# A change to a kernel

A Trainium2 kernel in raw Bass. Each change is traced through the code before it is run; then its result is given, and at the end why.

## The inputs

From the reference program:

~~~python
D_MODEL = 1024
BATCH = 1
SEQ = 512
DEPTH = 2
MIX_WIDTH = D_MODEL
A_HEADS = 4
A_HEAD_DIM = MIX_WIDTH // 2 // A_HEADS
A_WIDTH = A_HEADS * A_HEAD_DIM
B_HEADS = 4
B_HEAD_DIM = MIX_WIDTH // 2 // B_HEADS
B_WIDTH = B_HEADS * B_HEAD_DIM
IN_AB = A_WIDTH + 2 * B_WIDTH
CONV_WIDTH = 31
POOL_WINDOWS = (2, 4, 8, 16)
C_GROUPS = len(POOL_WINDOWS)
C_GROUP_DIM = D_MODEL // C_GROUPS
D_FF = int(math.ceil((8 * D_MODEL / 3) / 256) * 256)
N_EVEN = (DEPTH + 1) // 2
N_ODD = DEPTH // 2
RMS_EPS = 1e-6
LN_EPS = 1e-5
GRID_W = 64
CTX_LEN = 256
N_MIXERS = 2
BLOCK = 128
WINDOW = 128
HEAD_DIM = 64
A_HEADS_2 = D_MODEL // HEAD_DIM
A_KV_HEADS = max(1, A_HEADS_2 // 8)
B_HEADS_2 = D_MODEL // (2 * HEAD_DIM)
D_FF_2 = 4 * D_MODEL
N_MOD = 6
ROPE_BASE = 10000.0
SUBLN_EPS = 1e-5
NEG_INF = -1e30
DEEPNORM_ALPHA = (2 * DEPTH) ** 0.25
DEEPNORM_BETA = (8 * DEPTH) ** -0.25
N_A_LAYERS = (DEPTH + 1) // 2
N_B_LAYERS = DEPTH // 2
_drawn_inputs = setup_inputs
def setup_inputs(seed=0):
    out = dict(first_inputs(seed))
    for name, value in second_inputs(seed + 1).items():
        if name != "x":
            out[name + "_2"] = value
    return out
def setup_inputs(seed=0):
    import zlib
    import numpy as np
    out = dict(_drawn_inputs(seed))
    spreads = {}
    factors = {'conv_b': 3.7,
     'conv_ln_b': 7.282,
     'ctx_2': 3.409,
     'b_ada_2': 3.13,
     'a_wq_2': 5.403,
     'a_wk_2': 5.316,
     'a_sink_2': 8.0,
     'b_lq1_2': 64.0,
     'b_lk1_2': 64.0,
     'b_lq2_2': 8.0,
     'b_lk2_2': 64.0,
     'b_subln_g_2': 8.0}
    for name, (base, spread) in spreads.items():
        noise = np.random.default_rng([zlib.crc32(name.encode()), seed]).standard_normal(out[name].shape)
        drawn = base * np.exp(spread * noise) if base else spread * noise
        out[name] = __import__('jax').numpy.asarray(drawn.astype(out[name].dtype))
    for name, factor in factors.items():
        out[name] = (out[name] * factor).astype(out[name].dtype)
    return out
~~~

## The kernel

This version passes the check below. Parts that the changes do not touch are left out, as marked.

~~~python
import math
from contextlib import ExitStack
import numpy as np
import concourse.bass as bass
import concourse.mybir as mybir
F32 = mybir.dt.float32
F32R = mybir.dt.float32r
BF16 = mybir.dt.bfloat16
ALU = mybir.AluOpType
ACT = mybir.ActivationFunctionType
AX_X = mybir.AxisListType.X
P = 128
D = 1024
KT = D // P
T = 512
C = 256
TT = T + C
BLK = 2048
HALF = BLK // 2
RING = 3
QT = T // P
NTT = TT // P
DH = 64
# ... lines 24 to 29 left out
D_FF = 2816
FF_IT = D_FF // 256
D_FF2 = 4096
ML_IT = D_FF2 // 256
# ... lines 34 to 39 stand in the diff
LAM_INIT = 0.8 - 0.6 * math.exp(-0.3)
SCALE = DH ** -0.5
NEG = -1e30
SUB_SCALE = 2.0 ** -40
# ... lines 44 to 48 left out
LEAD = 3
# ... lines 50 to 52 left out
X_ONLY = [(0, T)]
X_CTX = [(0, T), (T, C)]
PASSES = {"l1": [(0, 1)], "l2": [(0,), (1,)], "l3": [(0,)], "n5": [(0, 1)]}
B_WIN = 0
B_WOUT = B_WIN + 6
FF_BLOCKS = 5 * FF_IT + 2
B_FF = [B_WOUT + 4, B_WOUT + 4 + FF_BLOCKS + 1]
B_POOL = B_FF[0] + FF_BLOCKS
# ... lines 61 to 69 left out
B_ML = [B_ML0, B_ML1]
# ... lines 71 to 81 left out
def build(nc, ins, out):
    ctx = ExitStack()
    with ctx:
# ... lines 85 to 87 left out
        def share(signal, phases):
            before = 0
            for phase, n in phases.items():
                shared[f"{phase}_{signal}"] = (signal, before)
                before += n
        with_ctx = ["l1", "l2"]
        norms = ["n1", "n2", "n3", "n4", "n5", "l1", "l2", "l3", "l4"]
        tiles = {n: KT for n in norms}
        share("sq", tiles)
# ... lines 97 to 103 stand in the diff
        share("mu", {n: 1 for n in norms[5:]})
        share("d", {"l1": 2 * KT, "l2": 2 * KT, "l3": KT, "l4": KT})
# ... lines 106 to 112 stand in the diff
                shared[f"{phase}_up"] = (f"{kind}_up", (2 if kind == "ff" else 1) * steps * n)
                shared[f"{phase}_down"] = (f"{kind}_down", (KT - 2) * steps * n)
                shared[f"{phase}_dfree"] = (f"{kind}_dfree", (KT * steps + 8) * n)
        for n in range(2):
            shared[f"ff{n}_ada"] = ("ada", ADA_PAIRS * n)
            shared[f"ff{n}_sel"] = ("ada_sel", ADA_PAIRS * n)
            shared[f"ff{n}_arow"] = ("ada_row", 2 * ADA_PAIRS * n)
        sems = {}
        def sem(name):
            name = shared.get(name, (name, 0))[0]
            if name not in sems:
                sems[name] = ctx.enter_context(nc.semaphore(name))
# ... lines 125 to 130 stand in the diff
        Ahi = sb("Ahi", [P, KT, TT], F32R)
        Ahi_at = nc.sbuf_base - 4 * KT * TT
        Alo = sb("Alo", [P, KT, TT], F32R)
        whi = sb("whi", [P, RING, BLK], F32R)
        raw = sb("raw", [P, RING, BLK])
        wlo = nc.alloc_sbuf_tensor_at("wlo", [P, RING, BLK], F32R, offset=nc.sbuf_base - 4 * RING * BLK)
        tmp = sb("tmp", [P, 4, TT])
        std = sb("std", [P, TT])
        std_r = nc.alloc_sbuf_tensor_at("std_r", [P, TT], F32R, offset=nc.sbuf_base - 4 * TT)
        rstd = sb("rstd", [P, TT])
# ... lines 141 to 143 left out
        ones = sb("ones", [P, P])
        epsr = sb("epsr", [P, 3])
        modT = sb("modT", [P, 2, N_MOD * KT, 2])
# ... lines 147 to 156 left out
        ARENA = 16128
# ... lines 158 to 171 left out
        c4 = nc.alloc_sbuf_tensor_at("c4", [P, KT, P], F32R, offset=arena_at + 4 * (ARENA - KT * P))
# ... lines 173 to 187 left out
        arow, at = carve(at, 2, 256)
        arow = arow[0:4]
# ... lines 190 to 224 left out
        ps = ctx.enter_context(nc.psum_tensor("ps", [P, 8, 512], F32))
# ... lines 226 to 232 left out
        def v(name, i, n=1):
            a = _cols[name][0] + i
            return vec[:, a:a + n]
# ... lines 236 to 271 left out
        def _(pool):
            def split(s, half, loaded, nth):
                part = slice(half * HALF, (half + 1) * HALF)
# ... lines 275 to 278 left out
                pool.tensor_tensor(wlo[:, s, part], raw[:, s, part], whi[:, s, part], ALU.subtract).then_inc(sem("w_split"), 1)
# ... lines 280 to 285 left out
            pool.wait_ge(*when("w_split", 2 * RING * -(-B_POOL // RING)))
            for k in range(6):
                pool.wait_ge(*when("pool_hi", k + 1))
                pool.tensor_tensor(Alo[:, k, 0:T], tmp[:, k % 4, 0:T], Ahi[:, k, 0:T], ALU.subtract).then_inc(sem("pool_lo"), 1)
            split_rings(-(-B_POOL // RING), -(-B_WOA // RING))
            with pool.Fori(0, 2) as g:
                for u in range(N_UNITS):
# ... lines 293 to 296 left out
                    pool.tensor_scalar(prob, prob, sm[:, u % 8, 2:3], 1.0, ALU.mult, ALU.mult).then_inc(sem("pA"), 1)
            def norm_residual(name, use, cols):
                width = sum(n for _, n in cols)
                pool.wait_ge(*when(f"{name}_m", len(cols) * KT))
                for i in range(KT + 1):
                    if i < KT:
                        pool.tensor_tensor(X[:, i, 0:width], X[:, i, 0:width], rstd[:, 0:width], ALU.mult).then_inc(sem(f"{name}_y"), 1)
                    if i >= 1:
                        pool.wait_ge(*when(f"{name}_y", i))
                        pool.tensor_scalar(X[:, i - 1, 0:width], X[:, i - 1, 0:width], rg[:, use, i - 1:i], rb[:, use, i - 1:i], ALU.mult,
                                           ALU.add).then_inc(sem(f"{name}_res"), 1)
# ... lines 308 to 318 left out
        def _(pe):
            def product(dst, cols, b, off, rhs, k, kn):
                mm = None
                for w, part in ((whi, 0), (whi, 1), (wlo, 0)):
                    for c, (c0, n) in enumerate(cols):
                        mm = pe.matmul(dst[c], w[:, b % RING, off:off + P], rhs(k, part, c0, n),
                                       start=(k == 0 and w is whi and part == 0), stop=(k == kn - 1 and w is wlo))
                return mm
            def a_rhs(k, part, c0, n):
# ... lines 328 to 334 stand in the diff
                    for n, (b, at) in enumerate(blocks):
                        if k % 4 == 0:
                            pe.wait_ge(*when("w_split", 2 * b + (k // 4 + 1)))
                        for j in range(2):
                            mm = product(dsts[2 * n + j], cols, at, k * 256 + j * P, a_rhs, k, KT)
                            if j == 0 and k == KT - 1:
# ... lines 341 to 348 stand in the diff
                    for c, (c0, n) in enumerate(cols):
                        mm = pe.matmul(ps[:, bank + c, 0:n], ones[:, :], src(k)[:, c0:c0 + n],
                                       start=(k == 0), stop=(k == KT - 1))
                    mm.then_inc(sem(name), 1)
            def squares(k):
                return tmp[:, k % 4, :]
            def rms(name, bank=0):
                column_sums(f"{name}_sum", bank, X_ONLY, squares, f"{name}_sq")
            def layernorm(name, cols, x_ready, x_before, bank=0):
                for k in range(KT):
                    pe.wait_ge(*when(x_ready, x_before + k + 1))
                    for c, (c0, n) in enumerate(cols):
                        mm = pe.matmul(ps[:, bank + c, 0:n], ones[:, :], X[:, k, c0:c0 + n],
                                       start=(k == 0), stop=(k == KT - 1))
                mm.then_inc(sem(f"{name}_mu"), 1)
# ... lines 364 to 370 stand in the diff
                for i in ((0, 2, 3) if ready else range(4)):
# ... lines 372 to 378 stand in the diff
            win = [(B_WIN + i, B_WIN + i) for i in range(6)]
            banks = [[ps[:, j, :]] for j in range(8)]
            columns("win_done", win[0:2], X_ONLY, banks[0:4], "n1_out")
            columns("win_done", win[2:3], X_ONLY, banks[4:6])
            columns("win_done", win[3:4], X_ONLY, banks[6:8])
            pe.wait_ge(*when("u", 2))
            columns("win_done", win[4:5], X_ONLY, banks[0:2])
            columns("win_done", win[5:6], X_ONLY, banks[2:4])
# ... lines 387 to 412 left out
            for h in range(4):
                pe.wait_ge(*when("conv", h + 1))
                pe.matmul(ps[:, 4 + h, :], ones[:, :], conv[:, h, :], start=True, stop=True).then_inc(sem("cmu"), 1)
            for h in range(4):
                pe.wait_ge(*when("csq", h + 1))
                if h == 0:
# ... lines 419 to 438 stand in the diff
                if m % 4 == 0:
                    pe.wait_ge(*when("w_split", 2 * b + (m // 4 + 1)))
                pe.wait_ge(*when(f"{name}_dfree", 8 * i + (m + 9 - slots)))
                dst = [ps[:, 4 + len(cols) * (m % slots) + c, 0:n] for c, (_, n) in enumerate(cols)]
# ... lines 443 to 464 stand in the diff
                    down(i, b + 4, at + 4, s)
                with pe.Fori(0, FF_IT // 3) as p:
                    for s in range(3):
                        at = B0 + 4 + 5 * s
                        step(3 * p + s, 15 * p + at, at, s)
                for i in range(FF_IT // 3 * 3, FF_IT - 1):
                    b = B0 + 4 + 5 * i
                    step(i, b, b, i % 3)
                i = FF_IT - 1
                b = B0 + 4 + 5 * i
                pe.wait_ge(*when(f"{name}_ada", i + 1))
                for e in range(2):
# ... lines 477 to 485 stand in the diff
                    pe.wait_ge(*when("w_split", 2 * B_POOL + g // 2 + 1))
                pe.wait_ge(*(when("pool_lo", 2 * g + 2) if g < 3 else when("pool_last", 2)))
                for m in range(2):
                    j = 2 * g + m
                    for k in range(2):
# ... lines 491 to 498 stand in the diff
            for k in range(KT):
                mm = product([ps[:, 0, :], ps[:, 1, 0:C]], X_CTX, B_KV + 1, k * 256, a_rhs, k, KT)
            mm.then_inc(sem("w_used"), 2)
# ... lines 502 to 506 left out
            dense("qA", B_WQA, X_CTX, None)
            def window_scores(u, g, e, h, n):
                q = qs[4 * e + h][:, n * P:(n + 1) * P]
                mid = 2 * (u % 2) * 512 + 512
                first, last = window(n)
# ... lines 512 to 553 left out
            with pe.Fori(0, 2) as g:
                pe.wait_ge(*when("ks", g + 1))
                for u in range(N_UNITS + LEAD + 3):
# ... lines 557 to 565 left out
                    four, part = divmod(u - LEAD - 4, 4)
# ... lines 567 to 571 left out
            def mlp(l, name, cols, ready):
                B0 = B_ML[l]
                slots = 4 // len(cols)
                dsts = [[ps[:, j * len(cols) + c, 0:n] for c, (_, n) in enumerate(cols)] for j in range(2)]
# ... lines 576 to 679 left out
        def _(act):
            def copy(dst, src, scale=1.0):
                return act.activation(dst, src, ACT.Copy, scale=scale)
            def norm_squares(name, src, ready, before, each, width):
                for k in range(KT):
                    if ready == "x":
                        act.wait_ge(*when(f"x{k // 4}", 16))
                    else:
                        act.wait_ge(*when(ready, before + each * (k + 1)))
                    if k >= 4:
                        act.wait_ge(*when(f"{name}_sum", k - 3))
                    act.activation(tmp[:, k % 4, 0:width], src[:, k, 0:width], ACT.Square).then_inc(sem(f"{name}_sq"), 1)
            def norm_std(name, bank, cols, eps):
                act.wait_ge(*when(f"{name}_sum", KT))
                for c, (c0, n) in enumerate(cols):
                    act.activation(std[:, c0:c0 + n], ps[:, bank + c, 0:n], ACT.Sqrt, scale=1.0 / D,
                                   bias=epsr[:, eps:eps + 1]).then_inc(sem(f"{name}_std"), 1)
            def split_hi(name, src, ready, each, width):
                for k in range(KT):
                    act.wait_ge(*when(ready, each * (k + 1)))
# ... lines 700 to 705 stand in the diff
                if split:
                    split_hi(name, normed, f"{name}_y", 1, T)
            def split_hi_modulated(name, use, cols):
                for nth, part in enumerate(PASSES[name]):
                    for k in range(KT):
                        act.wait_ge(*when(f"{name}_m", len(part) * (nth * KT + k + 1)))
                        for c in part:
                            c0, n = cols[c]
                            mm = act.activation(Ahi[:, k, c0:c0 + n], tmp[:, k % 4, c0:c0 + n], ACT.Identity,
                                                bias=s2[:, use, k, c:c + 1])
                        mm.then_inc(sem(f"{name}_hi"), 1)
# ... lines 717 to 731 left out
            for t, j in enumerate((2, 3, 6, 7)):
                if j % 2:
                    act.wait_ge(*block_used(B_WIN + j // 2))
                else:
                    act.wait_ge(*when("win_done", j // 2 + 1))
                act.activation(tmp[:, t, 0:T], ps[:, j, :], ACT.Sigmoid).then_inc(sem("sig"), 1)
            act.wait_ge(*when("csm_done", 1))
            for c in range(2):
                copy(csm[:, :, c * P:(c + 1) * P], ps[:, 4 + c, :].rearrange("p (h e) -> p h e", h=HEADS_A)).then_inc(sem("csm"), 1)
            for h in range(HEADS_A):
                j = 8 + h
                if j % 2:
                    act.wait_ge(*block_used(B_WIN + j // 2))
                else:
                    act.wait_ge(*when("win_done", j // 2 + 1))
                copy(pf[:, h, :], ps[:, h, :]).then_inc(sem("pf"), 1)
            def fourier_mid(h):
# ... lines 749 to 752 left out
                copy(zz[:, h % 2, :], psf[:, zb:zb + 1024]).then_inc(sem("z"), 1)
            def fourier_out(h):
                act.wait_ge(*when("y_done", h + 1))
                copy(Ahi[:, h, 0:T], ps[:, h, :]).then_inc(sem("mix_hi"), 1)
# ... lines 757 to 763 left out
            act.activation(csil[:, :, :], v("c", 0, 2 * KT).rearrange("p (k s) -> p k s", s=2), ACT.Silu).then_inc(sem("csil"), 1)
            act.wait_ge(*when("csil", 1))
            act.wait_ge(*when("c4", 1))
            copy(c4[:, :, 0:2], csil[:, :, :]).then_inc(sem("c4"), 1)
            for h in range(4):
                act.wait_ge(*when("cd", h + 1))
                act.activation(tmp[:, h, 0:T], conv[:, h, :], ACT.Square).then_inc(sem("csq"), 1)
            for h in range(4):
                act.wait_ge(*when("cvar", h + 1))
                act.activation(pf[:, h, :], ps[:, h, :], ACT.Sqrt, scale=1.0 / P, bias=epsr[:, 1:2]).then_inc(sem("cstd"), 1)
            for h in range(4):
                act.wait_ge(*when("cy", h + 1))
                act.activation(tmp[:, h, 0:T], conv[:, h, :], ACT.Silu, bias=v("conv_ln_b", h)).then_inc(sem("csilu"), 1)
# ... lines 777 to 801 stand in the diff
                        step(3 * p + s + 1, 15 * p + (B0 + 4 + 5 * s), (s + 1) % 3, False)
# ... lines 803 to 820 stand in the diff
                for q in range(4):
                    mm = copy(swap[32 * q:32 * q + 32, slot, :], src[32 * (q ^ 1):32 * (q ^ 1) + 32, :], scale)
                return mm
            act.wait_ge(*when("tables", 16 * 5))
            copy(maskb[:, 0, :], ident[:, :]).then_inc(sem("maskb"), 1)
            copy(maskb[:, 1:3, :], masks).then_inc(sem("maskb"), 1)
            for j in range(2):
                if j:
                    act.wait_ge(*block_used(B_KV))
                else:
                    act.wait_ge(*when("kvA_done", 1))
                bank = 4 + 2 * j
                copy(kd[:, j, T:TT], ps[:, bank + 1, 0:C])
                swap_halves(swapA, j, ps[:, bank, :], 1.0).then_inc(sem("kvA_swap"), 1)
            act.wait_ge(*block_used(B_KV + 1))
            copy(vT[:, 0:T], ps[:, 0, :])
            copy(vT[:, T:TT], ps[:, 1, 0:C]).then_inc(sem("kvA_evac"), 1)
            for j in range(8):
                if j % 2:
                    act.wait_ge(*block_used(B_WQA + j // 2))
                else:
                    act.wait_ge(*when("qA_done", j // 2 + 1))
                bank = 2 * (j % 4)
# ... lines 844 to 848 left out
                swap_halves(swapA, j % 2, ps[:, bank, :], SCALE).then_inc(sem("qA_swap"), 1)
            act.sem_inc(sem("ptA"), 2)
            act.sem_inc(sem("sA_free"), 2)
            with act.Fori(0, 2) as g:
                def take_query(e, h):
                    half = slice(DH * (h % 2), DH * (h % 2) + DH)
                    copy(qs[4 * e + h][half], O[half, bass.ds(4 * g + (2 * e + h // 2), 1), :].rearrange("p a t -> p (a t)")).then_inc(sem("qs_hi"), 1)
                act.wait_ge(*when("kvA_evac", 2))
                copy(kh[:, :], kd[:, bass.ds(g, 1), :].rearrange("p a t -> p (a t)")).then_inc(sem("ks_hi"), 1)
# ... lines 858 to 894 left out
            def mlp(l, name, cols):
                B0 = B_ML[l]
# ... lines 897 to 999 left out
        def _(dve):
# ... lines 1001 to 1003 left out
            def norm_rstd(name, n_std, width):
                dve.wait_ge(*when(f"{name}_std", n_std))
                dve.reciprocal(rstd[:, 0:width], std[:, 0:width]).then_inc(sem(f"{name}_rstd"), 1)
                dve.wait_ge(*when(f"{name}_rstd", 1))
# ... lines 1008 to 1010 left out
            def rms(name, g):
                norm_rstd(name, 1, T)
                for k in range(KT + 1):
                    if k < KT:
                        scaled(name, k, g, tmp[:, k % 4, 0:T]).then_inc(sem(f"{name}_y"), 1)
                    if k >= 1:
                        split_lo(f"{name}_out", f"{name}_hi", k - 1, tmp[:, (k - 1) % 4, 0:T], T)
# ... lines 1018 to 1054 left out
            dve.memset(c4[:, :, :].bitcast(F32), 0.0).then_inc(sem("c4"), 1)
            dve.wait_ge(*when("vec", 16))
            pairs = v("lq1", 0, 4 * DH).rearrange("p (i s d) -> p i s d", i=2, s=2)
            products = rstd[:, T:T + 2 * DH].rearrange("p (i d) -> p i d", i=2)
            dve.tensor_tensor(products, pairs[:, :, 0], pairs[:, :, 1], ALU.mult).then_inc(sem("lam"), 1)
            dve.wait_ge(*when("lam", 1))
            dve.tensor_reduce(lamt[:, 0:2], products, AX_X, ALU.add).then_inc(sem("lam"), 1)
            rms("n1", ("mix_g", 0))
            dve.wait_ge(*when("lam", 3))
            dve.tensor_tensor(lamt[:, 4:5], lamt[:, 2:3], lamt[:, 3:4], ALU.subtract).then_inc(sem("lam"), 1)
            dve.wait_ge(*when("lam", 4))
            dve.tensor_scalar(lamt[:, 5:6], lamt[:, 4:5], LAM_INIT, -1.0, ALU.add, ALU.mult).then_inc(sem("lam"), 1)
            dve.tensor_scalar(lamt[:, 6:7], v("subln_g", 0), 1.0 - LAM_INIT, SUB_SCALE, ALU.mult, ALU.mult).then_inc(sem("lam"), 1)
            dve.wait_ge(*when("upad", 1))
            w = _cols["conv_w"][0]
            for first in (0, 2):
                pair = (first, first + 1)
                for t in pair:
                    dve.wait_ge(*when("sig", t + 1))
                    dve.tensor_tensor(upad[:, t, PADC:PADC + T], ps[:, 2 * first + t % 2, :], tmp[:, t, 0:T],
                                      ALU.mult).then_inc(sem("u"), 1)
                dve.wait_ge(*when("u", first + 2))
                for t in pair:
                    dve.tensor_scalar(conv[:, t, :], upad[:, t, 0:T], vec[:, w + t * TAPS:w + t * TAPS + 1], v("conv_b", t),
                                      ALU.mult, ALU.add).then_inc(sem("tap"), 1)
                taps = first * (TAPS - 1)
                with dve.Fori(1, TAPS - 1) as tap:
                    for t in pair:
                        dve.wait_ge(*when("tap", 2 * tap + (taps + t - first - 1)))
                        dve.scalar_tensor_tensor(out=conv[:, t, :], in0=upad[:, t, bass.ds(tap, T)],
                                                 scalar=vec[:, bass.ds(tap + (w + t * TAPS), 1)], in1=conv[:, t, :],
                                                 op0=ALU.mult, op1=ALU.add).then_inc(sem("tap"), 1)
                for t in pair:
                    last = w + t * TAPS + TAPS - 1
                    dve.wait_ge(*when("tap", taps + 2 * (TAPS - 1) + t - first - 1))
                    dve.scalar_tensor_tensor(out=conv[:, t, :], in0=upad[:, t, TAPS - 1:TAPS - 1 + T], scalar=vec[:, last:last + 1],
                                             in1=conv[:, t, :], op0=ALU.mult, op1=ALU.add).then_inc(sem("conv"), 1)
            for h in range(HEADS_A):
                split_lo("mix_out", "mix_hi", h, ps[:, h, :], T)
            dve.wait_ge(*when("c4", 2))
            dve.tensor_tensor(c4[:, :, 2:4], csil[:, :, :], c4[:, :, 0:2], ALU.subtract).then_inc(sem("c4"), 1)
            for h in range(4):
                dve.wait_ge(*when("cmu", h + 1))
                dve.scalar_tensor_tensor(out=conv[:, h, :], in0=ps[:, 4 + h, :], scalar=-1.0 / P, in1=conv[:, h, :],
                                         op0=ALU.mult, op1=ALU.add).then_inc(sem("cd"), 1)
            for h in range(4):
                dve.wait_ge(*when("cstd", h + 1))
                dve.reciprocal(pf[:, h, :], pf[:, h, :]).then_inc(sem("crstd"), 1)
                dve.wait_ge(*when("crstd", h + 1))
                dve.wait_ge(*when("cd", h + 1))
                dve.scalar_tensor_tensor(out=conv[:, h, :], in0=conv[:, h, :], scalar=v("conv_ln_g", h), in1=pf[:, h, :],
# ... lines 1106 to 1134 stand in the diff
                                      ALU.subtract).then_inc(sem(f"{name}_h"), 1)
                def add_down(i, b_d, m):
                    if m % 4 == 3:
                        dve.wait_ge(*when("w_used", 2 * b_d + (m // 4 + 1)))
                    else:
                        dve.wait_ge(*when(f"{name}_down", 6 * i + (m - m // 4 + 1)))
                    dve.wait_ge(*when(f"{name}_dfree", 8 * i + m + 1))
# ... lines 1142 to 1156 stand in the diff
                    for s in range(3):
                        step(3 * p + s, 15 * p + (B0 + 4 + 5 * s), (s + 1) % 3)
                for i in range(FF_IT // 3 * 3, FF_IT - 1):
                    step(i, B0 + 4 + 5 * i, (i + 1) % 3)
# ... lines 1161 to 1168 stand in the diff
            dve.wait_ge(*when("icnt", 16))
            n_win = 0
            for g in range(4):
                for k in (2 * g, 2 * g + 1):
                    scaled("n3", k, ("mix_g", KT), hp[:, k, PADP:PADP + T]).then_inc(sem("hp"), 1)
# ... lines 1174 to 1177 left out
                for d in range(g + 1):
                    dst = (pa, pb)[d % 2]
# ... lines 1180 to 1182 left out
                    dve.tensor_tensor(dst[:, :, 0:width], src[:, :, 0:width], src[:, :, 1 << d:(1 << d) + width],
                                      ALU.add).then_inc(sem("win"), 1)
# ... lines 1185 to 1189 left out
                for m in range(2):
                    dve.tensor_tensor(other[:, m, 0:T], src[:, m, start:start + T], icnt[:, g, :], ALU.mult).then_inc(sem("win"), 1)
                n_win += 2
                dve.wait_ge(*when("win", n_win))
                if g >= 2:
                    dve.wait_ge(*when("pool_lo", 2 * g - 2))
                dve.tensor_tensor(tmp[:, 2 * (g % 2):2 * (g % 2) + 2, 0:T], other[:, :, 0:T],
                                  hp[:, 2 * g:2 * g + 2, PADP:PADP + T], ALU.subtract).then_inc(sem("pool_y"), 1)
# ... lines 1198 to 1212 stand in the diff
                    (1, 3, ("ln1_g", KT), ("ln1_b", KT))]
            for use, (layer, shift, gain, bias) in enumerate(uses):
                sc = modT[:, layer, (shift + 1) * KT:(shift + 2) * KT, :]
                dve.tensor_scalar(s1[:, use, :, :], sc, 1.0, None, ALU.add).then_inc(sem("mods"), 1)
                dve.tensor_scalar(rg[:, use, :], v(*gain, KT), ALPHA, None, ALU.mult).then_inc(sem("mods"), 1)
                if bias:
                    dve.tensor_scalar(rb[:, use, :], v(*bias, KT), ALPHA, None, ALU.mult).then_inc(sem("mods"), 1)
                else:
                    dve.tensor_copy(s2[:, use, :, :], modT[:, layer, shift * KT:(shift + 1) * KT, :]).then_inc(sem("mods"), 1)
            dve.wait_ge(*when("mods", 12))
            for use, (layer, shift, gain, bias) in enumerate(uses[1:], 1):
                for src in range(2):
                    dve.tensor_tensor(s2[:, use, :, src], s1[:, use, :, src], v(*bias, KT), ALU.mult).then_inc(sem("mods"), 1)
            dve.wait_ge(*when("mods", 18))
            for use, (layer, shift, gain, bias) in enumerate(uses):
                if bias:
                    dve.tensor_tensor(s2[:, use, :, :], s2[:, use, :, :], modT[:, layer, shift * KT:(shift + 1) * KT, :],
                                      ALU.add).then_inc(sem("mods"), 1)
                for src in range(2 if bias else 1):
                    dve.tensor_tensor(s1[:, use, :, src], s1[:, use, :, src], v(*gain, KT), ALU.mult).then_inc(sem("mods"), 1)
            dve.wait_ge(*when("mods", 28))
            dve.wait_ge(*when("tables", 16 * 5))
            norm_rstd("n5", 1, T)
            for k in range(KT + 1):
                if k < KT:
                    modulated("n5", 0, k, 0, 0, 0, T)
                    dve.tensor_scalar(tmp[:, k % 4, T:TT], X[:, k, T:TT], s1[:, 0, k, 1:2], None, ALU.mult).then_inc(sem("n5_m"), 1)
# ... lines 1240 to 1242 left out
            for k in range(KT):
                dve.tensor_scalar(X[:, k, T:TT], X[:, k, T:TT], ALPHA, None, ALU.mult)
                dve.scalar_tensor_tensor(out=X[:, k, 0:T], in0=X[:, k, 0:T], scalar=rg[:, 0, k:k + 1], in1=rstd[:, 0:T],
                                         op0=ALU.mult, op1=ALU.mult).then_inc(sem("n5_res"), 1)
            def rotate(dst, src, scale, half, plain_sem, rot_sem, out_sem):
                dve.scalar_tensor_tensor(out=dst, in0=src, scalar=scale, in1=cosq, op0=ALU.mult,
                                         op1=ALU.mult).then_inc(sem(plain_sem[0]), 1)
                dve.tensor_tensor(half, half, sinq, ALU.mult).then_inc(sem(rot_sem[0]), 1)
                dve.wait_ge(*when(plain_sem[0], plain_sem[1]))
                dve.wait_ge(*when(rot_sem[0], rot_sem[1]))
                dve.tensor_tensor(dst, dst, half, ALU.add).then_inc(sem(out_sem), 1)
# ... lines 1254 to 1267 left out
            with dve.Fori(0, 2) as g:
# ... lines 1269 to 1288 left out
                for u in range(N_UNITS + LEAD + 4):
# ... lines 1290 to 1303 left out
                    four, part = divmod(u - LEAD - 7, 4)
# ... lines 1305 to 1319 left out
            def mlp(l, name, cols):
                B0 = B_ML[l]
                width = sum(n for _, n in cols)
                dve.sem_inc(sem(f"{name}_dfree"), 8)
                def hidden(i, j, first=False):
                    dve.wait_ge(*when(f"{name}_relu", 2 * i + j + 1))
                    if not first:
                        dve.wait_ge(*when(f"{name}_h", 2 * i + j - 1))
                    r = tmp[:, 2 + j, 0:width]
                    dve.tensor_tensor(tmp[:, j, 0:width], r, r, ALU.mult).then_inc(sem(f"{name}_mul"), 1)
# ... lines 1330 to 1366 left out
            with dve.Fori(0, 4) as st:
# ... lines 1368 to 1373 left out
                def query_lo(m):
                    dve.wait_ge(*when("qkB_hi", 4 * st + m + 1))
                    for t in range(2):
                        rows = slice(DH * t, DH * t + DH)
# ... lines 1378 to 1382 left out
                def key_lo(m):
                    dve.wait_ge(*when("qkB_hi", 4 * st + 3 + m))
                    for t in range(2):
                        rows, other = slice(DH * t, DH * t + DH), slice(DH - DH * t, 2 * DH - DH * t)
# ... lines 1387 to 1463 left out
def constants():
# ... lines 1465 to 1471 left out
    both = np.stack([np.cos(ang), -np.sin(ang)])
# ... lines 1473 to 1490 left out
def stream(a):
    blocks = []
# ... lines 1493 to 1495 left out
    for f in range(2):
        ada = by_inputs(a["w_ada_2"][f])
        gate, up, down = by_inputs(a["ffn_w_gate"][f]), by_inputs(a["ffn_w_up"][f]), by_hidden(a["ffn_w_down"][f])
# ... lines 1499 to 1553 left out
~~~

## The check

Each version is built for the chip and then run in the instruction-level simulator with its race detector on. The run must end, and the outputs must be finite and agree with the reference within bounds. A version can fail by a data race, a semaphore race, a deadlock, NaN or inf, wrong values, a read of memory that it has not written, or a refusal by the build. The simulator fills memory that was never written with NaN and refuses most reads of bytes that still belong to an earlier tile. The race detector takes semaphore waits and drains, with what follows from them, as order. Queue order serves between TensorE's matmuls and transposes, except in the row-tile case below; on another engine it does not order a compute instruction's write after an earlier compute instruction's read, whatever the distance. It also counts as data races, when nothing orders them, two engines on one PSUM bank and 32-partition quadrant, reads included; two matmuls from different row tiles of one tiling mode into one bank and quadrant; and two Pool instructions in which different Q7 cores both read or both write the same 16 partitions, the cores being counted from each operand's start partition. A wait on an engine's compute instruction covers its earlier compute instructions. Most reads of SBUF or PSUM bytes last written under another tensor's name are refused, padding included.

## Change 1, to the kernel above

~~~diff
--- before.py
+++ after.py
@@ -34,6 +34,7 @@
 N_MOD = 6
 ADA_PAIRS = N_MOD * D // 512
 RMS_EPS = 1e-6
+SUM_LAG = 2
 LN_EPS = 1e-5
 N_SMALL = 3
 ALPHA = 4.0 ** 0.25
@@ -97,7 +98,7 @@
         share("sum", tiles)
         share("std", {n: 2 if n in with_ctx else 1 for n in norms})
         share("rstd", {n: 1 for n in norms})
-        share("y", {n: KT for n in norms if n not in ("n3", "n5")})
+        share("y", {n: KT for n in norms if n not in ("n2", "n3", "n4", "n5")})
         for signal in ("hi", "out"):
             share(signal, {n: 2 * KT if n == "l2" else KT for n in norms if n not in ("n3", "l4")})
         share("m", {"n5": 2 * KT, "l1": 2 * KT, "l2": 2 * KT, "l3": KT})
@@ -106,7 +107,7 @@
         share("res", {"n5": KT, "l1": KT, "l2": KT, "l3": KT, "l4": KT})
         for kind, steps in (("ff", FF_IT), ("ml", ML_IT)):
             pair = (kind + "0", kind + "1")
-            for signal in ("silu" if kind == "ff" else "relu", "mul", "hi", "h"):
+            for signal in ("silu" if kind == "ff" else "relu", "mul", "hi", "h", *(("gate", "lin") if kind == "ff" else ())):
                 for n, phase in enumerate(pair):
                     shared[f"{phase}_{signal}"] = (f"{kind}_{signal}", 2 * steps * n)
             for n, phase in enumerate(pair):
@@ -125,6 +126,10 @@
             return sems[name]
         def when(name, count):
             return sem(name), count + shared.get(name, (name, 0))[1]
+        def read_by(k):
+            if k % 4 == 3:
+                return when("w_used", 2 * (B_WOUT + 3) + k // 4 + 1)
+            return when("wout_read", k + 1 - k // 4)
         def block_used(b):
             return when("w_used", 2 * b + 2)
         X = sb("X", [P, KT, TT])
@@ -328,7 +333,7 @@
                 return (Ahi, Alo)[part][:, k, c0:c0 + n]
             def h_rhs(slot):
                 return lambda k, part, c0, n: (hhi, hlo)[part][:, slot, k, c0:c0 + n]
-            def columns(name, blocks, cols, dsts, ready=None):
+            def columns(name, blocks, cols, dsts, ready=None, sums=None, read=None):
                 for k in range(KT):
                     if ready:
                         pe.wait_ge(*when(ready, k + 1))
@@ -341,8 +346,15 @@
                                 mm.then_inc(sem(name), 1)
                             if j == 1 and k == 3 and n == 0:
                                 mm.then_inc(sem("w_used"), 1)
+                            if j == 1 and k % 4 != 3 and read:
+                                mm.then_inc(sem(read), 1)
                             if j == 1 and k == KT - 1:
                                 mm.then_inc(sem("w_used"), 2 if n else 1)
+                    if sums and k >= SUM_LAG:
+                        sums(k - SUM_LAG)
+                if sums:
+                    for k in range(KT - SUM_LAG, KT):
+                        sums(k)
             def column_sums(name, bank, cols, src, src_ready):
                 for k in range(KT):
                     pe.wait_ge(*when(src_ready, k + 1))
@@ -364,7 +376,7 @@
                 column_sums(f"{name}_sum", bank + 2, cols, squares, f"{name}_sq")
             def done(mm, name, ends_block):
                 mm.then_inc(sem("w_used" if ends_block else name), 2 if ends_block else 1)
-            def dense(name, b0, cols, ready, first_two=True):
+            def dense(name, b0, cols, ready, read=None):
                 slots = 8 // len(cols)
                 dst = [[ps[:, (j % slots) * len(cols) + c, 0:n] for c, (_, n) in enumerate(cols)] for j in range(8)]
                 blocks = [(b0 + i, b0 + i) for i in range(4)]
@@ -372,7 +384,8 @@
                     both = bool(ready) and i == 0
                     if 2 * i + 2 > slots:
                         pe.wait_ge(*when(f"{name}_evac", 2 * i + 2 - slots))
-                    columns(f"{name}_done", blocks[i:i + 1 + both], cols, dst[2 * i:], ready if both else None)
+                    columns(f"{name}_done", blocks[i:i + 1 + both], cols, dst[2 * i:], ready if both else None,
+                            read=read if i == 3 else None)
             pe.wait_ge(*when("setup", 1))
             rms("n1")
             pe.wait_ge(*when("n1_std", 1))
@@ -419,20 +432,20 @@
                     pe.wait_ge(*when("mix_out", 4))
                 pe.matmul(ps[:, h, :], ones[:, :], tmp[:, h, 0:T], start=True, stop=True).then_inc(sem("cvar"), 1)
             pe.wait_ge(*when("cstd", 4))
-            dense("wout", B_WOUT, X_ONLY, "mix_out")
-            def ada(b, slot, e):
+            dense("wout", B_WOUT, X_ONLY, "mix_out", "wout_read")
+            def ada(b, slot, e, bank=6):
                 for k in range(KT):
                     if k % 4 == 0:
                         pe.wait_ge(*when("w_split", 2 * b + (k // 4 + 1)))
                     for w in (whi, wlo):
-                        mm = pe.matmul(ps[:, 6 + e, 0:256], c4[:, k, :], w[:, slot, k * 256:(k + 1) * 256],
+                        mm = pe.matmul(ps[:, bank + e, 0:256], c4[:, k, :], w[:, slot, k * 256:(k + 1) * 256],
                                        start=(k == 0 and w is whi), stop=(k == KT - 1 and w is wlo))
                     if k % 4 == 3:
                         mm.then_inc(sem("w_used"), 1)
-            def ada_select(name, pairs):
+            def ada_select(name, pairs, bank=6):
                 pe.wait_ge(*when(f"{name}_arow", 2 * pairs))
                 for j in range(4):
-                    mm = pe.matmul(ps[:, 6, 2 * j:2 * j + 2], arow[0:4, j // 2, (j % 2) * P:(j % 2 + 1) * P],
+                    mm = pe.matmul(ps[:, bank, 2 * j:2 * j + 2], arow[0:4, j // 2, (j % 2) * P:(j % 2 + 1) * P],
                                    sel4[:, :], start=True, stop=True)
                 mm.then_inc(sem(f"{name}_sel"), 1)
             def down_job(name, i, b, at, m, rhs, cols, slots):
@@ -443,22 +456,29 @@
                 for k in range(2):
                     mm = product(dst, cols, at, m // 4 * HALF + k * 512 + m % 4 * P, rhs, k, 2)
                 mm.then_inc(sem("w_used" if m % 4 == 3 else f"{name}_down"), 1)
-            def swiglu(f, name, ready):
+            def swiglu(f, name, norm, evac):
                 B0 = B_FF[f]
+                def sums(k):
+                    pe.wait_ge(*when(f"{norm}_sq", k + 1))
+                    if k == 0:
+                        pe.wait_ge(*when(evac, 7))
+                    pe.matmul(ps[:, 6, :], ones[:, :], tmp[:, k % 4, 0:T], start=(k == 0),
+                              stop=(k == KT - 1)).then_inc(sem(f"{norm}_sum"), 1)
                 def up(i, b, at):
                     for part in range(2):
                         ada(b + 2 * part, (at + 2 * part) % RING, part)
-                        pe.wait_ge(*when(f"{name}_silu" if part == 0 else f"{name}_mul", 2 * i))
+                        pe.wait_ge(*when(f"{name}_gate" if part == 0 else f"{name}_lin", 2 * i))
                         columns(f"{name}_up", [(b + 2 * part + 1, at + 2 * part + 1)], X_ONLY, banks[2 * part:2 * part + 2])
                     ada_select(name, i + 1)
                 def down(i, b, at, slot):
                     pe.wait_ge(*when(f"{name}_h", 2 * i + 2))
                     for m in range(KT):
                         down_job(name, i, b, at, m, h_rhs(slot), X_ONLY, 2)
+                pe.wait_ge(*when(evac, 6))
                 for e in range(2):
-                    ada(B0 + e, (B0 + e) % RING, e)
-                columns(f"{name}_up", [(B0 + 2, B0 + 2), (B0 + 3, B0 + 3)], X_ONLY, banks[0:4], ready)
-                ada_select(name, 1)
+                    ada(B0 + e, (B0 + e) % RING, e, bank=4)
+                columns(f"{name}_up", [(B0 + 2, B0 + 2), (B0 + 3, B0 + 3)], X_ONLY, banks[0:4], f"{norm}_out", sums)
+                ada_select(name, 1, bank=4)
                 def step(i, b, at, s):
                     pe.wait_ge(*when(f"{name}_ada", i + 1))
                     up(i + 1, b, at)
@@ -477,9 +497,8 @@
                     ada(b + e, (b + e) % RING, e)
                 ada_select(name, i + 2)
                 down(i, b + 2, b + 2, i % 3)
-            rms("n2")
             pe.wait_ge(*when("c4", 3))
-            swiglu(0, "ff0", "n2_out")
+            swiglu(0, "ff0", "n2", "wout_evac")
             rms("n3")
             for g in range(4):
                 if g % 2 == 0:
@@ -491,8 +510,7 @@
                         mm = product([ps[:, j, :]], X_ONLY, B_POOL, g // 2 * HALF + k * 512 + g % 2 * 256 + m * P,
                                      lambda k, part, c0, n: a_rhs(2 * g + k, part, c0, n), k, 2)
                     mm.then_inc(sem("w_used" if j % 4 == 3 else "pool_done"), 1)
-            rms("n4")
-            swiglu(1, "ff1", "n4_out")
+            swiglu(1, "ff1", "n4", "pool_evac")
             rms("n5")
             columns("kvA_done", [(B_KV, B_KV)], X_CTX, [[ps[:, 4, :], ps[:, 5, 0:C]], [ps[:, 6, :], ps[:, 7, 0:C]]], "n5_out")
             pe.wait_ge(*when("w_split", 2 * B_KV + 4))
@@ -700,6 +718,22 @@
                     copy(Ahi[:, k, 0:width], src(k)).then_inc(sem(f"{name}_hi"), 1)
             def normed(k):
                 return tmp[:, k % 4, 0:T]
+            def rms_of_sums(name, g, ready, free, between):
+                def square(k):
+                    if k >= 4:
+                        act.wait_ge(*when(f"{name}_sum", k - 3))
+                    act.activation(tmp[:, k % 4, 0:T], X[:, k, 0:T], ACT.Square).then_inc(sem(f"{name}_sq"), 1)
+                for k in range(KT):
+                    act.wait_ge(*ready(k))
+                    if free:
+                        act.wait_ge(*free(k))
+                    copy(Ahi[:, k, 0:T], X[:, k, 0:T], v(g[0], g[1] + k)).then_inc(sem(f"{name}_hi"), 1)
+                    if k < 4:
+                        square(k)
+                between()
+                for k in range(4, KT):
+                    square(k)
+                norm_std(name, 6, X_ONLY, 0)
             def rms(name, bank, ready, before, split=True):
                 norm_squares(name, X, ready, before, 1, T)
                 norm_std(name, bank, X_ONLY, 0)
@@ -777,25 +811,22 @@
             for h in range(4):
                 act.wait_ge(*when("csilu", h + 1))
                 copy(Ahi[:, 4 + h, 0:T], tmp[:, h, 0:T]).then_inc(sem("mix_hi"), 1)
-            def swiglu(f, name):
+            def swiglu(f, name, norm):
                 B0 = B_FF[f]
-                def rows(b_a, gap):
+                def rows(b_a, gap, bank=6):
                     for e in range(2):
                         act.wait_ge(*block_used(b_a + gap * e))
-                        copy(arow[:, e, :], ps[0:4, 6 + e, 0:256]).then_inc(sem(f"{name}_arow"), 1)
+                        copy(arow[:, e, :], ps[0:4, bank + e, 0:256]).then_inc(sem(f"{name}_arow"), 1)
                 def step(i, b, slot, first):
-                    rows(b, 1 if first else 2)
+                    if not first:
+                        rows(b, 2)
                     for j in range(2):
-                        if j:
-                            act.wait_ge(*block_used(b + 2 if first else b + 1))
-                        else:
-                            act.wait_ge(*when(f"{name}_up", 2 * i + 1))
-                        if not first:
-                            act.wait_ge(*when(f"{name}_mul", 2 * i + j - 1))
-                        act.activation(tmp[:, 2 + j, 0:T], ps[:, j, :], ACT.Silu).then_inc(sem(f"{name}_silu"), 1)
+                        act.wait_ge(*when(f"{name}_gate", 2 * i + j + 1))
+                        act.activation(tmp[:, 2 + j, 0:T], tmp[:, 2 + j, 0:T], ACT.Silu).then_inc(sem(f"{name}_silu"), 1)
                     for j in range(2):
                         act.wait_ge(*when(f"{name}_mul", 2 * i + j + 1))
                         copy(hhi[:, slot, j, 0:T], tmp[:, j, 0:T]).then_inc(sem(f"{name}_hi"), 1)
+                rms_of_sums(*norm, lambda: rows(B0, 1, 4))
                 step(0, B0, 0, True)
                 with act.Fori(0, FF_IT // 3) as p:
                     for s in range(3):
@@ -803,18 +834,16 @@
                 for i in range(FF_IT // 3 * 3 + 1, FF_IT):
                     step(i, B0 + 5 * i - 1, i % 3, False)
                 rows(B0 + 4 + 5 * (FF_IT - 1), 1)
-            rms("n2", 0, "wout_evac", 0)
             act.dma_start(icnt.rearrange("p a b -> p (a b)"), ins["icnt"]).then_inc(sem("icnt"), 16)
-            swiglu(0, "ff0")
+            swiglu(0, "ff0", ("n2", ("ffn_g", 0), lambda k: when("wout_evac", k + 1), read_by))
             rms("n3", 0, "ff0_dfree", 8 * FF_IT, split=False)
             for k in range(KT):
                 act.wait_ge(*when("pool_y", k // 2 + 1))
                 copy(Ahi[:, k, 0:T], tmp[:, k % 4, 0:T]).then_inc(sem("pool_hi"), 1)
             act.wait_ge(*when("pool_lo", 6))
-            rms("n4", 0, "pool_evac", 0)
             for name, dst in (("cosq", cosq), ("sinq", sinq), ("masks", masks.rearrange("p a k -> p (a k)"))):
                 act.dma_start(dst, ins[name]).then_inc(sem("tables"), 16)
-            swiglu(1, "ff1")
+            swiglu(1, "ff1", ("n4", ("ffn_g", KT), lambda k: when("pool_evac", 2 * (k // 2) + 2), None))
             rms("n5", 0, "ff1_dfree", 8 * FF_IT, split=False)
             split_hi_modulated("n5", 0, X_CTX)
             def swap_halves(swap, slot, src, scale):
@@ -1106,29 +1135,48 @@
                                          op0=ALU.mult, op1=ALU.mult).then_inc(sem("cy"), 1)
             for h in range(4):
                 split_lo("mix_out", "mix_hi", 4 + h, tmp[:, h, 0:T], T)
-            for j in range(8):
-                if j % 2:
-                    dve.wait_ge(*block_used(B_WOUT + j // 2))
-                else:
-                    dve.wait_ge(*when("wout_done", j // 2 + 1))
-                dve.tensor_tensor(X[:, j, 0:T], ps[:, j, :], X[:, j, 0:T], ALU.add).then_inc(sem("wout_evac"), 1)
-            def swiglu(f, name):
+            def split_lo_gained(name, k, g):
+                dve.wait_ge(*when(f"{name}_hi", k + 1))
+                dve.scalar_tensor_tensor(out=Alo[:, k, 0:T], in0=X[:, k, 0:T], scalar=v(g[0], g[1] + k), in1=Ahi[:, k, 0:T],
+                                         op0=ALU.mult, op1=ALU.subtract).then_inc(sem(f"{name}_out"), 1)
+            for j in range(10):
+                if j < 8:
+                    if j % 2:
+                        dve.wait_ge(*block_used(B_WOUT + j // 2))
+                    else:
+                        dve.wait_ge(*when("wout_done", j // 2 + 1))
+                    dve.tensor_tensor(X[:, j, 0:T], ps[:, j, :], X[:, j, 0:T], ALU.add).then_inc(sem("wout_evac"), 1)
+                if j == 5:
+                    for k in range(6):
+                        split_lo_gained("n2", k, ("ffn_g", 0))
+                if j >= 8:
+                    split_lo_gained("n2", j - 2, ("ffn_g", 0))
+            def swiglu(f, name, norm):
                 B0 = B_FF[f]
                 dve.sem_inc(sem(f"{name}_dfree"), 8)
-                def mods(pair):
+                def mods(pair, bank=6):
                     dve.wait_ge(*when(f"{name}_sel", pair + 1))
                     a = _cols["b_ada"][0] + f * 2 * N_MOD * KT
-                    dve.tensor_tensor(modT[:, f, bass.ds(4 * pair, 4), :].rearrange("p k s -> p (k s)"), ps[:, 6, 0:8],
+                    dve.tensor_tensor(modT[:, f, bass.ds(4 * pair, 4), :].rearrange("p k s -> p (k s)"), ps[:, bank, 0:8],
                                       vec[:, bass.ds(8 * pair + a, 8)], ALU.add).then_inc(sem(f"{name}_ada"), 1)
-                def hidden(i, b_u, j, first=False):
+                def scaled_gate(i, b_g, j):
+                    if j:
+                        dve.wait_ge(*block_used(b_g))
+                    else:
+                        dve.wait_ge(*when(f"{name}_up", 2 * i + 1))
+                    dve.tensor_tensor(tmp[:, 2 + j, 0:T], ps[:, j, :], rstd[:, 0:T], ALU.mult).then_inc(sem(f"{name}_gate"), 1)
+                def scaled_up(i, b_u, j, first=False):
                     if j:
                         dve.wait_ge(*block_used(b_u))
                     else:
                         dve.wait_ge(*when(f"{name}_up", 2 * i + 2))
-                    dve.wait_ge(*when(f"{name}_silu", 2 * i + j + 1))
                     if not first:
                         dve.wait_ge(*when(f"{name}_h", 2 * i + j - 1))
-                    dve.tensor_tensor(tmp[:, j, 0:T], ps[:, 2 + j, :], tmp[:, 2 + j, 0:T], ALU.mult).then_inc(sem(f"{name}_mul"), 1)
+                    dve.tensor_tensor(tmp[:, j, 0:T], ps[:, 2 + j, :], rstd[:, 0:T], ALU.mult).then_inc(sem(f"{name}_lin"), 1)
+                def hidden(i, j):
+                    dve.wait_ge(*when(f"{name}_silu", 2 * i + j + 1))
+                    dve.wait_ge(*when(f"{name}_lin", 2 * i + j + 1))
+                    dve.tensor_tensor(tmp[:, j, 0:T], tmp[:, j, 0:T], tmp[:, 2 + j, 0:T], ALU.mult).then_inc(sem(f"{name}_mul"), 1)
                 def hidden_lo(i, slot, j):
                     dve.wait_ge(*when(f"{name}_hi", 2 * i + j + 1))
                     dve.tensor_tensor(hlo[:, slot, j, 0:T], tmp[:, j, 0:T], hhi[:, slot, j, 0:T],
@@ -1142,15 +1190,24 @@
                     dve.tensor_tensor(X[:, m, 0:T], ps[:, 4 + m % 2, :], X[:, m, 0:T], ALU.add).then_inc(sem(f"{name}_dfree"), 1)
                 def step(i, b, slot):
                     for j in range(2):
-                        hidden(i + 1, b + 3, j)
+                        scaled_gate(i + 1, b + 1, j)
+                    for j in range(2):
+                        scaled_up(i + 1, b + 3, j)
+                    for j in range(2):
+                        hidden(i + 1, j)
                     mods(i + 1)
                     for m in range(KT):
                         add_down(i, b + 4, m)
                         if m < 2:
                             hidden_lo(i + 1, slot, m)
+                norm_rstd(norm, 1, T)
                 for j in range(2):
-                    hidden(0, B0 + 3, j, True)
-                mods(0)
+                    scaled_gate(0, B0 + 2, j)
+                for j in range(2):
+                    scaled_up(0, B0 + 3, j, True)
+                for j in range(2):
+                    hidden(0, j)
+                mods(0, 4)
                 for j in range(2):
                     hidden_lo(0, 0, j)
                 with dve.Fori(0, FF_IT // 3) as p:
@@ -1161,8 +1218,7 @@
                 mods(FF_IT)
                 for m in range(KT):
                     add_down(FF_IT - 1, B0 + FF_BLOCKS - 1, m)
-            rms("n2", ("ffn_g", 0))
-            swiglu(0, "ff0")
+            swiglu(0, "ff0", "n2")
             for a in (0, PADP + T):
                 dve.memset(hp[:, :, a:a + PADP], 0.0).then_inc(sem("hp"), 1)
             norm_rstd("n3", 1, T)
@@ -1198,15 +1254,19 @@
             for k in (6, 7):
                 dve.wait_ge(*when("pool_hi", k + 1))
                 dve.tensor_tensor(Alo[:, k, 0:T], tmp[:, k % 4, 0:T], Ahi[:, k, 0:T], ALU.subtract).then_inc(sem("pool_last"), 1)
-            for j in range(8):
-                if j % 4 == 3:
-                    dve.wait_ge(*when("w_used", 2 * B_POOL + j // 4 + 1))
-                else:
-                    dve.wait_ge(*when("pool_done", j - j // 4 + 1))
-                dve.scalar_tensor_tensor(out=X[:, j, 0:T], in0=ps[:, j, :], scalar=v("pool_scale", j), in1=X[:, j, 0:T],
-                                         op0=ALU.mult, op1=ALU.add).then_inc(sem("pool_evac"), 1)
-            rms("n4", ("ffn_g", KT))
-            swiglu(1, "ff1")
+            for g in range(6):
+                if g < 4:
+                    for j in (2 * g, 2 * g + 1):
+                        if j % 4 == 3:
+                            dve.wait_ge(*when("w_used", 2 * B_POOL + j // 4 + 1))
+                        else:
+                            dve.wait_ge(*when("pool_done", j - j // 4 + 1))
+                        dve.scalar_tensor_tensor(out=X[:, j, 0:T], in0=ps[:, j, :], scalar=v("pool_scale", j), in1=X[:, j, 0:T],
+                                                 op0=ALU.mult, op1=ALU.add).then_inc(sem("pool_evac"), 1)
+                if 1 <= g < 5:
+                    for k in (2 * g - 2, 2 * g - 1):
+                        split_lo_gained("n4", k, ("ffn_g", KT))
+            swiglu(1, "ff1", "n4")
             dve.wait_ge(*when("ff0_ada", ADA_PAIRS))
             dve.wait_ge(*when("ff1_ada", ADA_PAIRS))
             uses = [(0, 0, ("final_g", 0), None), (0, 3, ("ln1_g", 0), ("ln1_b", 0)), (1, 0, ("ln2_g", 0), ("ln2_b", 0)),
~~~

### Trace

1. Hunks in order.
 - `SUM_LAG = 2`.
 - Share of `y` loses n2 and n4; `ff_gate` and `ff_lin` are shared over ff0/ff1; `read_by(k)` is added.
 - `columns` gains `sums` and `read`; `dense` drops `first_two` and gains `read`.
 - wout counts `wout_read`; `ada`/`ada_select` gain `bank`.
 - PE `swiglu` sums squares in bank 6 during the first columns, with the first ada in banks 4 and 5.
 - ACT `rms_of_sums` writes Ahi = X·g; Silu runs in place in tmp[2+j].
 - ACT loses rms n2/n4, so the icnt and table DMAs issue earlier.
 - DVE gains `split_lo_gained`, `scaled_gate`, `scaled_up`; rstd is applied after the matmul; evacuations interleave with splits.

2. Counts of `wout_read`. Only dense trip i=3 passes `read`, one block, so n=0. At j=1 the increments fall at k=0,1,2,4,5,6, values 1..6. `k + 1 - k // 4` gives 1,2,3,4,5,6. For k=3 and 7, `2 * (B_WOUT + 3) + k // 4 + 1` meets the w_used increments at k=3 and k=7. No instruction gets both, since `k % 4 != 3` excludes them. Matches.

3. May Ahi[k] be overwritten while wout still reads it? `act.wait_ge(*free(k))` waits for the last block's product at k; earlier blocks precede it on PE, where queue order serves. The older DVE reads of Ahi in `split_lo("mix_out", ...)` precede wout_evac 1. Alo[k] is written after n2_hi k+1, which follows the same wait. Closed.

4. Does the n2 start deadlock? DVE evacuates j=0..5, then splits k=0..5, needing n2_hi 6. ACT hi 5 needs wout_evac 6 (given) and wout_read 5; trip i=3 has `2*i+2 > slots` as 8 > 8, false, so PE needs no evacuation. ACT squares 0..3 have no wait. DVE then evacuates 6 and 7, and ACT gives hi 7 and 8. PE waits evac 6, does both adas, and enters columns at n2_out 1. At k=2, `sums(0)` waits sq 1 and evac 7. ACT `between()` needs only the two adas, already before columns. At k=6, `sums(4)` wants sq 5; square 4 wants sum 1, given at k=2. At k=7, sq 6 wants sum 2. After the loop sums 6 and 7 run. No cycle.

5. Banks. Ada writes 4 and 5 after evac 6; columns write 0..3; sums write 6 after evac 7 (j=6 read). ACT rows read 4 and 5, and `ada_select(name, 1, bank=4)` waits arow 2. `mods(0, 4)` reads bank 4. Could the first down job hit bank 4 early, since dfree starts at 8? PE's step opens with `pe.wait_ge(*when(f"{name}_ada", i + 1))`, met by mods(0). That same wait covers bank 6: norm_std read it before std, and DVE's norm_rstd precedes mods(0). Bank 7's evac 8 also precedes it. Closed.

6. Square buffers. n2: tmp[0..3] were read by DVE in mix_out splits, before wout_evac 1; ACT's own mix_hi reads were waited by those splits. Squares 4..7 wait sum k-3, so PE has read the old slot. n4: tmp[0], tmp[1] (k=4,5) were read by Pool, covered by ACT's `pool_lo` 6; tmp[2], tmp[3] (k=6,7) were read by DVE pool_last, which precedes the evacuations. ACT's own pool_hi reads are covered through those waits. Closed.

7. n4 with `free` None. `2 * (k // 2) + 2` for k=0,1 is evac 2, after products j=0,1, the only products here that read Ahi/Alo 0 and 1; k=6,7 take evac 8. DVE: g=1 splits 0,1; g=2 splits 2,3; g=3 splits 4,5; g=4 splits 6,7; g=5 none. Each has been evacuated a group before. Pool's and DVE's reads of Ahi were waited on by PE (`pool_lo`, `pool_last`). Closed.

8. Hidden path. Step 0: gate j=0 waits up 1; j=1 waits block_used(B0+2), whose second increment comes at k=7, n=0, j=1. Up waits up 2 and block_used(B0+3). In `step`, PE's gate block is b+1 and up block b+3, agreeing with DVE. PE `up(i)` waits gate 2i and lin 2i before overwriting banks 0..3: all reads of the earlier step. Each signal totals 2·11 = 22, matching the share.

9. Is tmp[2+j] rewritten while `hidden` of the previous step reads it on the same DVE? hidden gives mul, ACT waits mul and gives hi, and hidden_lo waits hi before the next step's scaled_gate. tmp[j]: scaled_up waits h 2i+j-1, its own last read, and ACT's copy is behind hi. ACT Silu waits gate; hidden waits silu and lin, so the Trainium skill's warning on same-engine read-after-write for VectorE is met. Closed.

10. Does ACT moving rows before Silu stall? rows wait the adas b and b+2; PE needs gate and lin of the prior step between them, both from DVE without the new Silu. Closed.

11. rstd now lives through all 11 steps; the next printed write is n3's reciprocal, after n3_std, which follows ff0_dfree. `norm_rstd` waits its own reciprocal. X is not written again until add_down, after std, hence after every ACT square; DVE's own split reads pass through n2_out, PE, up. Values: rstd is per column and commutes with the product; Ahi+Alo still give X·g.

12. Earlier DMAs. icnt now issues after csilu 4 and the cy waits; conv, pf, csil and Fourier readers are finished by the waits printed (`cy`, `y_done`, `cd`). Tables issue after pool_y 4, which DVE reaches after its last read of hp, icnt and window buffers. The arena layout is left out, but both moments lie after the earlier phases' readers shown.

13. Operands: ACT Copy takes a per-partition scale, which the Trainium skill allows as a `[128,1]` pointer operand; scaled_gate and scaled_up each have one PSUM input, the other rstd in SBUF, within the one-PSUM-input rule. Three semaphores are added; their total cannot be formed. Phase order of shared hi, out, sq and sum counts is 8 per norm, kept.

14. Forecast: no fault found. The riskiest new access is the bank 4 reuse by ada, select and down, closed by the `_ada` wait. What remains is the unseen arena layout and semaphore total. The version should pass.

Verdict before the run: it passes the check (chance of passing: 86 in 100).

### Result

The version passed the check.

## Why change 1 passed

A near version deadlocked:

~~~text
DeadlockException: Deadlock detected!
simulate(): machine quiescent with 29 timeline(s) still parked — deadlock:
  core 0 I-11209: parked on SemWait { wait: SyncWait { sync_type: semaphore, id: 206, ant_name: Some("hi"), wait_mode: sem_ge_imm, wait_value: Some(17), wait_reg: None }, receive_overhead_ns: 7 }
  core 0 I-13768: parked on SemWait { wait: SyncWait { sync_type: semaphore, id: 112, ant_name: Some("w_used"), wait_mode: sem_ge_reg, wait_value: None, wait_reg: Some("SP_tmp_122") }, receive_overhead_ns: 0 }
[cut]
~~~

From that version to this one:

~~~diff
--- before.py
+++ after.py
@@ -719,5 +719,5 @@
             def normed(k):
                 return tmp[:, k % 4, 0:T]
-            def rms_of_sums(name, g, ready, free):
+            def rms_of_sums(name, g, ready, free, between):
                 def square(k):
                     if k >= 4:
@@ -731,4 +731,5 @@
                     if k < 4:
                         square(k)
+                between()
                 for k in range(4, KT):
                     square(k)
@@ -826,6 +827,5 @@
                         act.wait_ge(*when(f"{name}_mul", 2 * i + j + 1))
                         copy(hhi[:, slot, j, 0:T], tmp[:, j, 0:T]).then_inc(sem(f"{name}_hi"), 1)
-                rows(B0, 1, 4)
-                rms_of_sums(*norm)
+                rms_of_sums(*norm, lambda: rows(B0, 1, 4))
                 step(0, B0, 0, True)
                 with act.Fori(0, FF_IT // 3) as p:
~~~

The riskiest spot is the start of n4, where ACT, DVE and PE each wait on another. PE opens `swiglu` with `pe.wait_ge(*when(evac, 6))` before either ada. For n4, DVE gives `pool_evac` 4 by g=1, then `split_lo_gained` waits for `n4_hi` 1. ACT must therefore issue its `hi` copies before it waits for an ada. In `rms_of_sums` it does: copies k=0 and 1 need only `pool_evac` 2, and `between()` follows all eight copies. DVE then reaches `pool_evac` 6 at g=2, PE runs the adas, and `rows(B0, 1, 4)` returns.

The near version put `rows(B0, 1, 4)` ahead of `rms_of_sums(*norm)`. ACT waited for `block_used(B0)`, PE for `pool_evac` 6, and DVE, with 4 given, for `n4_hi` 1. The message fits: `hi` is shared, n1 and n2 take 8 each and n3 none, so value 17 is `n4_hi` 1. The parked `w_used` wait, with register `SP_tmp_122`, is likely the weight loader starved behind this cycle. n2 survives that order because DVE gives `wout_evac` 6 at j=5, before its first split.

The deciding rule, borne out by the deadlock and its repair, is that an engine parked on a wait issues nothing later in its stream.

On a chip. No chip run of this version is shown, and a pass in the simulator leaves that open.

The trace in hindsight. The forecast was right. Step 4 traced the n2 start fully, with `between()` after the copies. But n2 tolerates either order; the sensitive start is n4, where PE's wait for `pool_evac` 6 meets DVE's split after 4. Step 7 listed the n4 splits without PE's ada or ACT's `rows`, and step 14 named bank 4 as the riskiest access, so the ordering that matters went unnamed.

Step 10, "moving rows before Silu": the old `step` already called `rows` first. Its "gate and lin of the prior step between them" is also wrong: PE waits for `gate` between the two adas, but for `lin` only after the second. Step 13, "8 per norm": l2 takes `2 * KT` = 16 of `hi` and `out`.

Step 12 rested on the left-out arena layout, and step 13 on an unformed semaphore total; the pass settles both for the check.

To carry over. When a helper is called twice with different producers, trace its cross-engine start for each call; a wait placed before the increments that another engine needs may be harmless in one call and a cycle in the other.
